# Transformer blocks with three attention variants, gated feed-forward layers and RMS norms

A Trainium2 kernel in raw Bass, and a series of changes to it. Each change is traced through the code, then its result is given.

The kernel runs one program on each of five engines and orders them by counting semaphores. Weight blocks are streamed into a four-slot buffer `raw`; Pool splits each into `w_hi` and `w_lo` (two slots), and PE multiplies high and low parts in three passes into eight PSUM banks, raising `block_done` per block. ACT evacuates banks, writes high parts into `a_hi` and squares chunks for the norms. DVE adds the squares, scales chunks through the four `tmp` slots and writes low parts into `a_lo`, sharing them with Pool for the splits in `POOL_LOWS`. Tables such as `START`, `LOW_AT`, `GROUP_AT` and `ADDED_AT` turn a phase and an index into the semaphore value to await.

## The inputs

The reference program's inputs, by name, type and shape:

~~~text
x: float32 [1, 512, 1024]
p: float32 [1, 1, 512, 256]
ln_pre_mix: float32 [1, 1024]
w_in: float32 [1, 1024, 2560]
sgu_ln_g: float32 [1, 128]
sgu_ln_b: float32 [1, 128]
w_spatial: float32 [1, 4, 128, 128]
b_spatial: float32 [1, 4, 128]
attn_out_norm: float32 [1, 512]
sgu_out_norm: float32 [1, 512]
w_out: float32 [1, 1024, 1024]
ln_post_mix: float32 [1, 1024]
ln_pre_ffn: float32 [1, 1024]
w_gate_up: float32 [1, 1024, 5632]
w_down: float32 [1, 2816, 1024]
ln_post_ffn: float32 [1, 1024]
w_pe_gate: float32 [1, 1024, 1024]
b_pe_gate: float32 [1, 1024]
w_pe_proj: float32 [1, 256, 1024]
c_2: float32 [1, 1024]
ada_w_2: float32 [2, 1024, 6144]
ada_b_2: float32 [2, 6144]
norm_mix_2: float32 [2, 1024]
norm_ffn_2: float32 [2, 1024]
sb_w_in_2: float32 [1, 1024, 3072]
sb_w_out_2: float32 [1, 1024, 1024]
dsa_w_in_2: float32 [1, 1024, 2760]
dsa_q_norm_2: float32 [1, 128]
dsa_k_norm_2: float32 [1, 128]
dsa_w_uv_2: float32 [1, 16, 128, 64]
dsa_w_out_2: float32 [1, 1024, 1024]
rel_bias_2: float32 [32, 16]
ffn_w_up_2: float32 [2, 1024, 5632]
ffn_conv_w_2: float32 [2, 3, 5632]
ffn_conv_b_2: float32 [2, 5632]
ffn_w_down_2: float32 [2, 2816, 1024]
~~~

## The kernel

This version passes the check below. Parts that the changes do not touch are left out, as marked.

~~~python
from contextlib import ExitStack
import math
import numpy as np
import concourse.bass as bass
from concourse import mybir
F32 = mybir.dt.float32
F32R = mybir.dt.float32r
BF16 = mybir.dt.bfloat16
U32 = mybir.dt.uint32
ACT = mybir.ActivationFunctionType
ALU = mybir.AluOpType
P = 128
S = 512
D = 1024
DC = D // P
TT = S // P
ATT = 512
A_HEADS, A_HD = 8, 64
GROUPS = 4
FF = 2816
FC = FF // P
PLE = 256
B_HEADS, B_HD = 16, 64
D_HEADS, D_LAT, D_V = 16, 128, 64
IDX_HEADS, IDX_DIM = 8, 64
TOPK = 128
BUCKETS, MAX_DIST = 32, 128
EPS = 1e-6
NEG = -1e30
TAKEN = -3e38
BLOCK = D
RAW = 4
SPLIT = 2
X_PARTS = 4
MOD = 6 * DC
SPAN = 640
ADA_STEP = 8
PHASES = [("z", 4), ("u", 4), ("q", 4), ("k", 4), ("v", 4), ("out1", 8), ("gu1", 2 * FC), ("down1", FC),
          ("pe_proj", 2), ("pe_gate", 8),
          ("bq", 8), ("bk", 8), ("bv", 8), ("out2", 8), ("gu2", 2 * FC), ("down2", FC),
          ("qi", 4), ("ki", 1), ("lat", 1), ("dq", 16), ("uv", 1), ("out3", 8), ("gu3", 2 * FC), ("down3", FC)]
START, _n = {}, 0
for _name, _count in PHASES:
    START[_name] = _n
    _n += _count
N_BLOCKS = _n
COUNT = dict(PHASES)
TILES = [("z", "act", 4), ("u", "act", 4), ("q", "act", 4), ("k", "act", 4), ("v", "act", 4), ("out1", "act", 8),
         ("gu1", "dve", 44), ("pe_proj", "act", 8), ("pe_gate", "act", 8), ("bq", "act", 8), ("bk", "act", 8),
         ("bv", "act", 8), ("out2", "x", 8), ("gu2", "dve", 44), ("qi", "act", 4), ("ki", "act", 1),
         ("lat", "act", 1), ("dq", "act", 16), ("uv", "act", 8), ("out3", "x", 8), ("gu3", "dve", 44)]
FREED, _t = {}, {"act": 0, "dve": 0, "x": 0}
for _name, _eng, _count in TILES:
# ... lines 54 to 56 left out
SPLITS = [("pre_mix", 8), ("sgu", 4), ("attn", 4), ("pre_ffn", 8), ("down1", FC), ("p", 2), ("pe_gate", 8), ("mix0", 8),
          ("battn", 8), ("ffn0", 8), ("down2", FC), ("mix1", 8), ("dattn", 8), ("ffn1", 8), ("down3", FC)]
SPLIT_AT, _n = {}, 0
for _name, _count in SPLITS:
    SPLIT_AT[_name] = _n
    _n += _count
POOL_LOWS = ["pre_mix", "pre_ffn", "mix0", "ffn0", "mix1", "ffn1"]
POOL_AT = {name: DC // 2 * n for n, name in enumerate(POOL_LOWS)}
LOW_AT, _n = {}, 0
for _name, _count in SPLITS:
    LOW_AT[_name] = _n
    _n += _count // 2 if _name in POOL_LOWS else _count
NORM_GROUPS = {"pre_mix": (8,), "sgu": (4,), "attn": (3, 1), "post_mix": (7, 1), "pre_ffn": (4, 3, 1),
               "post_ffn": (2, 2, 2, 1, 1), "mix0": (7, 1), "ffn0": (7, 1), "mix1": (2, 2, 2, 1, 1), "ffn1": (7, 1)}
NORM_INDEX = {name: n for n, name in enumerate(NORM_GROUPS)}
NORM_CHUNKS = {name: sum(groups) for name, groups in NORM_GROUPS.items()}
SQUARE_AT, GROUP_AT, ADDED_AT, _k, _g = {}, {}, {}, 0, 0
for _name, _groups in NORM_GROUPS.items():
    SQUARE_AT[_name], GROUP_AT[_name], ADDED_AT[_name] = _k, _g, _k - _g
    _k, _g = _k + sum(_groups), _g + len(_groups)
def square_place(name, c):
    before = 0
    for g, size in enumerate(NORM_GROUPS[name]):
        if c < before + size:
            return g, c - before, ADDED_AT[name] + c - g - 1
        before += size
X_AT = {"post_mix": 0, "post_ffn": 8, "pe_gate": 16, "out2": 24, "down2": 32, "out3": 40, "down3": 48}
T_AT = {"pre_mix": 0, "sgu": 8, "attn": 12, "pre_ffn": 16, "mix0": 24, "ffn0": 32, "mix1": 40, "ffn1": 48}
VECS = [("ln_pre_mix", 8), ("attn_out_norm", 4), ("sgu_out_norm", 4), ("ln_post_mix", 8), ("ln_pre_ffn", 8),
# ... lines 86 to 91 left out
N_VECS = _n
CONSTS = ["ident", "ones", "neg_ones", "neg_suffix", "upper", "causal", "strict"]
def two_blocks(nc, x_in, p_in, vecs_in, stream_in, ada_in, consts_in, bias_in, onehot_in, rel_in, wi_in,
               sgu_g_in, sgu_b_in, bs_in, ws_in, c_in, scratch, out):
    ctx = ExitStack()
    def sb(name, shape, dt=F32, stack=None):
        return (stack or ctx).enter_context(nc.sbuf_tensor(name, shape, dt))
    def sem(name):
        return ctx.enter_context(nc.semaphore(name))
    with ctx:
# ... lines 102 to 153 left out
        bank = [ctx.enter_context(nc.psum_tensor(f"bank{i}", [P, S], F32)) for i in range(8)]
# ... lines 155 to 163 left out
        def vec(name, c, n=1):
            return vecs[:, VEC[name] + c:VEC[name] + c + n]
        def mod(layer, which, c):
            return mods[:, layer * MOD + which * DC + c:layer * MOD + which * DC + c + 1]
        def f32(ap):
            return ap.bitcast(F32)
# ... lines 170 to 203 left out
        def freed(name, n):
            eng, before = FREED[name]
            if eng == "x":
                return x_ready, X_AT[name] + n
            return banks_free[eng], 4 + before[eng] + n
        def low_done(name, c):
            if name not in POOL_LOWS:
                return lo_ready, LOW_AT[name] + c + 1
            return (lo_pool_ready, POOL_AT[name] + c // 2 + 1) if c % 2 else (lo_ready, LOW_AT[name] + c // 2 + 1)
        def pe_begin(pe, name):
            before = FREED[name][1]
            pe.wait_ge(banks_free["act"], 4 + before["act"])
            pe.wait_ge(banks_free["dve"], 4 + before["dve"])
        def pe_three_passes(pe, o, lhs_hi, lhs_lo, rhs_hi, rhs_lo, start, stop, **kw):
            pe.matmul(o, lhs_hi, rhs_hi, start=start, stop=False, **kw)
            pe.matmul(o, lhs_hi, rhs_lo, start=False, stop=False, **kw)
            return pe.matmul(o, lhs_lo, rhs_hi, start=False, stop=stop, **kw)
        def pe_tile(pe, name, j, i, split=None, first_bank=0):
            s = (START[name] + j) % SPLIT
            pe.wait_ge(split_ready, START[name] + 1 + i)
            counter, value = freed(name, i - 3)
            pe.wait_ge(counter, value)
            order = (4, 5, 6, 7, 0, 1, 2, 3) if name == "out1" else range(DC)
            for n, k in enumerate(order):
                if split == "attn":
                    pe.wait_ge(*low_done("sgu" if n < 4 else "attn", n % 4))
                elif split is not None:
                    pe.wait_ge(*low_done(split, n))
                m = pe_three_passes(pe, bank[(j + first_bank) % 4][:], w_hi[:, s, k * P:(k + 1) * P], w_lo[:, s, k * P:(k + 1) * P],
                                    a_hi[:, k, :], a_lo[:, k, :], n == 0, n == DC - 1)
            m.then_inc(block_done, 1)
        def pe_tiles(pe, name, split=None):
            n = COUNT[name]
            pe_begin(pe, name)
            if split is not None:
                for j in range(4):
                    pe_tile(pe, name, j, j, split if j == 0 else None)
            done = 4 if split is not None else 0
            if (n - done) // 4 > 1:
                with pe.Fori(done // 4, n // 4) as r:
                    for j in range(4):
                        pe_tile(pe, name, j, r * 4 + j)
                done = n // 4 * 4
            for i in range(done, n):
                pe_tile(pe, name, i % 4, i)
        def pe_token_tiles(pe, name, halves=1):
            pe_begin(pe, name)
            for h in range(halves):
                for b in range(4):
                    i = 4 * h + b
                    s = (START[name] + i) % SPLIT
                    pe.wait_ge(split_ready, START[name] + i + 1)
                    for t in range(TT):
                        if h and b == 0:
                            pe.wait_ge(*freed(name, t + 1))
                        for k2 in range(2):
                            k = 2 * b + k2
                            hi, lo = w_hi[:, s, k2 * S:(k2 + 1) * S], w_lo[:, s, k2 * S:(k2 + 1) * S]
                            xh, xl = a_hi[:, k, t * P:(t + 1) * P], a_lo[:, k, t * P:(t + 1) * P]
                            if name == "z" and t == 0:
                                pe.wait_ge(*low_done("pre_mix", k))
                            m = pe_three_passes(pe, bank[t][:], xh, xl, hi, lo, k == 0, k == DC - 1)
                    m.then_inc(block_done, 1)
        def sum_columns(name):
            return (bank[0] if name in ("post_ffn", "mix1") else bank[4])[:, 0:TT]
        def pe_sum_group(pe, name, g):
            size, before = NORM_GROUPS[name][g], sum(NORM_GROUPS[name][:g])
            if size > 1:
                pe.wait_ge(sq_added, ADDED_AT[name] + before + size - g - 1)
            else:
                pe.wait_ge(sq_ready, SQUARE_AT[name] + before + 1)
            for t in range(TT):
                m = pe.matmul(sum_columns(name)[:, t:t + 1], square_sum[:, (GROUP_AT[name] + g) % 2, t * P:(t + 1) * P], ones[:, 0:1],
                              start=g == t == 0, stop=g == len(NORM_GROUPS[name]) - 1, skip_group_check=True)
            m.then_inc(group_used, 1)
        def pe_spread(pe, name):
            pe.wait_ge(diag_ready, NORM_INDEX[name] + 1)
            pe.matmul(rstd_bank[:], ones, diag[:].rearrange("p t i -> p (t i)"), start=True, stop=True).then_inc(rstd_ready, 1)
        def pe_norm(pe, name, first=0):
            for g in range(first, len(NORM_GROUPS[name])):
                pe_sum_group(pe, name, g)
            pe_spread(pe, name)
        def pe_down(pe, name, n, norm=None):
            def chunk(j, i, start=False, stop=False):
                hi, lo = (first_hi, first_lo) if start else (a_hi[:, j, :], a_lo[:, j, :])
                s = (START[name] + j) % SPLIT
                pe.wait_ge(split_ready, START[name] + 1 + i)
                pe.wait_ge(lo_ready, LOW_AT[name] + 1 + i)
                for c in (4, 5, 6, 7, 0, 1, 2, 3) if start else range(DC):
                    if start and c == 0:
                        pe_begin(pe, {"down1": "pe_proj", "down2": "qi", "down3": "end"}[name])
                    m = pe_three_passes(pe, bank[c][:], w_hi[:, s, c * P:(c + 1) * P], w_lo[:, s, c * P:(c + 1) * P],
                                        hi, lo, start, stop, skip_group_check=True)
                    if stop and c < DC - 1:
                        m.then_inc(down_done, 1)
                    elif c == (3 if start else DC - 1):
                        m.then_inc(block_done, 1)
                    if stop and norm and c in (5, 7):
                        pe_sum_group(pe, norm, c // 2 - 2)
            for j in range(4):
                chunk(j, j, start=j == 0)
            with pe.Fori(1, FC // 4) as r:
                for j in range(4):
                    chunk(j, r * 4 + j)
            for i in range(FC // 4 * 4, FC):
                chunk(i % 4, i, stop=i == FC - 1)
        def attention(name, heads):
            sems = {k: sem(f"{name}_{k}") for k in
                    ("scores", "scaled", "masked", "exp", "rden", "normed", "turned", "copied", "out", "evac")}
            units = [(h, i) for h in range(heads) for i in range(TT)]
            return sems, units
# ... lines 315 to 317 left out
        def out_bank(h):
            return bank[6 + (h // 2) % 2]
# ... lines 320 to 407 left out
        B_PLACE = [(0, 0), (1, 0), (2, 0), (1, 384)]
        B_COLS = [S, S, 256]
        B_ORDER = (1, 2, 0)
        B_TILES = {1: (1, 3), 2: (2,), 0: (0,)}
# ... lines 412 to 415 left out
        def b_bank(h, n):
            return bank[((0, 1, 2), (3, 5, 6))[h % 2][n]]
        def b_slice(flat, slots, h, n, cols=None, at=0):
            o = (h % slots) * 1280 + n * S + at
            return flat[:, o:o + (B_COLS[n] if cols is None else cols)]
        def soft_buf(h, n):
            return b_slice(y_flat, 3, h, n)
        def sp_high(h, n, cols=None, at=0):
            return b_slice(hi_flat, 2, h, n, cols, at)
        def sp_low(h, n, cols=None, at=0):
            return b_slice(lo_flat, 2, h, n, cols, at)
        def weight_buf(h, n, cols=None, at=0):
            return b_slice(bias_flat, 3, h, n, cols, at)
        def b_values(h, j):
            return (tmp, probs_t)[h // 8][:, j, P * (h % 8 // 2):P * (h % 8 // 2) + P]
        def pe_stick(pe):
            for step in range(B_HEADS + 2):
                if step < B_HEADS:
                    h = step
                    for n in B_ORDER:
                        if h >= 2:
                            pe.wait_ge(b_a, 3 * (h - 2) + B_ORDER.index(n) + 1)
                        for j in B_TILES[n]:
                            at = B_PLACE[j][1]
                            w = S - P * j
                            pe.matmul(b_bank(h, n)[:, at:at + w], big[:, 16 + h // 2, j * P:(j + 1) * P],
                                      big[:, h, j * P:S], start=j != 3, stop=True, skip_group_check=True)
                            m = pe.matmul(b_bank(h, n)[:, at:at + P], ident_b[:], strict_b[:], start=False, stop=True,
                                          skip_group_check=True)
                        m.then_inc(b_z, 1)
                if 1 <= step <= B_HEADS:
                    h = step - 1
                    for n in B_ORDER:
                        pe.wait_ge(b_lo, 3 * h + (3 if n == 0 else 2))
                        for j in B_TILES[n]:
                            at = B_PLACE[j][1]
                            for j2 in range(j, TT):
                                n2, at2 = B_PLACE[j2]
                                w = S - P * j2
                                for part in (sp_high, sp_low):
                                    m = pe.matmul(b_bank(h, n)[:, at + P * (j2 - j):at + P * (j2 - j) + w],
                                                  (neg_suffix_r if j2 == j else neg_ones_r)[:], part(h, n2, w, at2),
                                                  start=False, stop=True, skip_group_check=True)
                        m.then_inc(b_e, 1)
                if step >= 2:
                    h = step - 2
                    pe.wait_ge(b_a, 3 * (h + 1))
                    if h >= 2:
                        pe.wait_ge(b_evac, h - 1)
                    o = bank[(4, 7)[h % 2]]
                    for j in range(TT):
                        n, at = B_PLACE[j]
                        w = S - P * j
                        m = pe.matmul(o[:, P * j:S], b_values(h, j), weight_buf(h, n, w, at), start=j == 0, stop=j == TT - 1)
                    m.then_inc(b_out, 1)
# ... lines 471 to 486 left out
        def dve_low_of_bank(v, name, c, b):
            v.wait_ge(hi_ready, SPLIT_AT[name] + c + 1)
            v.tensor_tensor(a_lo[:, c, :], b[:], f32(a_hi[:, c, :]), ALU.subtract).then_inc(lo_ready, 1)
        def act_stick(a):
            for step in range(B_HEADS + 3):
# ... lines 492 to 511 left out
        def act_squares(a, name, srcs, waits):
            for c, src in enumerate(srcs):
                a.wait_ge(*waits(c))
                act_square(a, name, c, src)
# ... lines 516 to 527 left out
        def inverse_index(name):
            return NORM_INDEX[name] + 2 * (name == "ffn1")
        def act_rms(a, name):
            a.wait_ge(inverse_step, 5 * inverse_index(name) + 1)
            a.activation(rms[:, 0, :], rms[:, 1, :], ACT.Sqrt).then_inc(rms_ready, 1)
# ... lines 533 to 544 left out
        def dve_diag(v, name, add=True):
            s = NORM_INDEX[name]
            if add:
                dve_add_squares(v, name)
            v.wait_ge(group_used, GROUP_AT[name] + len(NORM_GROUPS[name]))
            dve_inverse(v, rms, sum_columns(name), P * NORM_CHUNKS[name], (rms_ready, s + 1), inverse_index(name))
            dve_write_diag(v).then_inc(diag_ready, 1)
            v.wait_ge(rstd_ready, s + 1)
        def dve_add_square(v, name, c):
            g, place, added = square_place(name, c)
            if place:
                v.wait_ge(sq_ready, SQUARE_AT[name] + c + 1)
                if place > 1:
                    v.wait_ge(sq_added, added)
                group = square_sum[:, (GROUP_AT[name] + g) % 2, :]
                v.tensor_tensor(group, group, squares[:, added % 2, :], ALU.add).then_inc(sq_added, 1)
        def dve_add_squares(v, name):
            for c in range(NORM_CHUNKS[name]):
                dve_add_square(v, name, c)
        def dve_write_diag(v):
            return v.tensor_tensor(diag[:], ident.unsqueeze(1).broadcast_to([P, TT, P]),
                                   rms[:, 1, :].unsqueeze(2).broadcast_to([P, TT, P]), ALU.mult)
        def write_low(e, sem_done, split, c, shift=None, first=0):
            e.wait_ge(hi_ready, SPLIT_AT[split] + c + 1)
            hi, lo = f32(a_hi[:, first + c, :]), a_lo[:, first + c, :]
            if shift is None:
                e.tensor_tensor(lo, tmp[:, c % 4, :], hi, ALU.subtract).then_inc(sem_done, 1)
            else:
                e.scalar_tensor_tensor(lo, tmp[:, c % 4, :], shift(c), hi, ALU.add, ALU.subtract).then_inc(sem_done, 1)
        def dve_scale_split(v, name, split, chunks, srcs, gain, shift=None, first=0):
            shared = split in POOL_LOWS
            for c in range(chunks + 1):
                if c < chunks:
                    if shared and c in (5, 7):
                        v.wait_ge(*low_done(split, c - 4))
                    v.scalar_tensor_tensor(tmp[:, c % 4, :], srcs(c), gain(c), rstd_bank[:], ALU.mult, ALU.mult).then_inc(scaled_ready, 1)
                if c >= 1 and not (shared and (c - 1) % 2):
                    write_low(v, lo_ready, split, c - 1, shift, first)
        def act_high(a, name, chunks, shift=None, first=0):
            for c in range(chunks):
                a.wait_ge(scaled_ready, T_AT[name] + c + 1)
                if shift is None:
                    a.activation(a_hi[:, first + c, :], tmp[:, c % 4, :], ACT.Copy).then_inc(hi_ready, 1)
                elif c % 2 == 0:
                    a.activation(a_hi[:, first + c, :], tmp[:, c % 4, :], ACT.Identity, bias=shift(c)).then_inc(hi_ready, 1)
                else:
                    a.activation(a_hi[:, first + c, :], tmp[:, c % 4, :], ACT.Identity, bias=shift(c))
                    a.activation(tmp[:, c % 4, :], tmp[:, c % 4, :], ACT.Identity, bias=shift(c)).then_inc(hi_ready, 1)
        first_hi, first_lo = lat_hi[:], lat_lo[:]
        def act_split_first_hidden(a, name):
            if name == "down1":
                a.wait_ge(*freed("gu1", 2))
            else:
                a.wait_ge(hidden_ready, 2 + FC * (name == "down3") + 1)
            a.activation(first_hi, big[:, 0, :], ACT.Copy).then_inc(hi_ready, 1)
        def dve_split_first_hidden(v, name):
            v.wait_ge(hi_ready, SPLIT_AT[name] + 1)
            v.tensor_tensor(first_lo, big[:, 0, :], f32(first_hi), ALU.subtract).then_inc(lo_ready, 1)
        def act_split_hidden(a, name):
            for t in range(1, FC):
# ... lines 605 to 613 left out
        def dve_split_hidden(v, name):
            for t in range(1, FC):
                v.wait_ge(hi_ready, SPLIT_AT[name] + t + 1)
                v.tensor_tensor(a_lo[:, t % 4, :], big[:, t, :], f32(a_hi[:, t % 4, :]), ALU.subtract).then_inc(lo_ready, 1)
        def wait_down(e, n, c):
            if c < DC - 1:
                e.wait_ge(down_done, (DC - 1) * n + c + 1)
            else:
                e.wait_ge(block_done, START[("down1", "down2", "down3")[n]] + FC)
# ... lines 623 to 631 left out
            def load(j, b):
                sp.wait_ge(split_ready, b - (RAW - 1))
                sp.dma_start(raw[:, j, :], stream_in[bass.ds(b, 1)].rearrange("o p n -> (o p) n")).then_inc(raw_landed[j], 16)
# ... lines 635 to 644 left out
        def _(pool):
            def split(j, s, b, turn, wait=True):
                pool.wait_ge(raw_landed[j], turn * 16 + 16)
                if wait:
                    pool.wait_ge(block_done, b - (SPLIT - 1))
                pool.sem_inc(split_begun, 1)
                pool.tensor_scalar(w_hi[:, s, :], raw[:, j, :], 1.0, 1.0, ALU.mult, ALU.mult).then_inc(high_ready, 1)
                pool.wait_ge(high_ready, b + 1)
                pool.tensor_tensor(w_lo[:, s, :], raw[:, j, :], f32(w_hi[:, s, :]), ALU.subtract).then_inc(split_ready, 1)
            def pool_lows(name):
                for c in range(1, DC, 2):
                    write_low(pool, lo_pool_ready, name, c)
            def split_stream(first, end):
                turns = (end - first) // RAW
                with pool.Fori(0, turns) as r:
                    for j in range(first, first + RAW):
                        split(j % RAW, j % SPLIT, r * RAW + j, r + j // RAW)
                for b in range(first + turns * RAW, end):
                    split(b % RAW, b % SPLIT, b, b // RAW)
            pool.memset(big[64:P, 0:A_HEADS:2, :], 0.0).then_inc(zeroed, 1)
            pool.wait_ge(zeroed, 1)
            pool.memset(big[0:64, 1:A_HEADS:2, :], 0.0).then_inc(zeroed, 1)
            pool.wait_ge(zeroed, 2)
            for b in range(SPLIT):
                split(b, b, b, 0, wait=False)
            pool_lows("pre_mix")
            split_stream(SPLIT, START["gu1"] + SPLIT)
            pool_lows("pre_ffn")
            split_stream(START["gu1"] + SPLIT, START["bq"] + SPLIT)
            pool.wait_ge(x_ready, X_AT["pe_gate"] + DC)
            pool.wait_ge(split_ready, START["bq"] + SPLIT)
            pool.memset(big[64:P, 0:B_HEADS:2, :], 0.0).then_inc(zeroed, 1)
            pool.wait_ge(zeroed, 3)
            pool.memset(big[0:64, 1:B_HEADS:2, :], 0.0).then_inc(zeroed, 1)
            pool.wait_ge(zeroed, 4)
            pool_lows("mix0")
            split_stream(START["bq"] + SPLIT, START["out2"] + SPLIT)
            for h in range(B_HEADS):
                for n in (1, 2, 0):
                    pool.wait_ge(b_hi, 3 * h + (1, 2, 0).index(n) + 1)
                    if h >= 2 and n == 1:
                        pool.wait_ge(b_e, 3 * (h - 1))
                    pool.tensor_tensor(sp_low(h, n), soft_buf(h, n), f32(sp_high(h, n)), ALU.subtract).then_inc(b_lo, 1)
            split_stream(START["out2"] + SPLIT, START["gu2"] + SPLIT)
            pool_lows("ffn0")
            split_stream(START["gu2"] + SPLIT, START["qi"] + SPLIT)
# ... lines 691 to 695 left out
        def _(pe):
            pe.wait_ge(masks_ready, 4)
            pe_norm(pe, "pre_mix")
            pe.wait_ge(onehot_landed, 32)
            big_flat = big[:].rearrange("p c s -> p (c s)")
# ... lines 701 to 704 left out
            pe_token_tiles(pe, "z")
            pe_tiles(pe, "u")
            pe_tiles(pe, "q")
            pe.wait_ge(z_normed, 2 * 16 + TT)
            pe.wait_ge(ws_masked, 1)
            for g in range(GROUPS):
# ... lines 711 to 715 left out
                m.then_inc(mixed_ready, 1)
            pe_tiles(pe, "k")
            pe_token_tiles(pe, "v")
            pe_norm(pe, "sgu")
            pe.wait_ge(*freed("v", 4))
            pe.wait_ge(mixed_step, 4)
            pe.wait_ge(zeroed, 2)
            pe_attention(pe, a_sems, a_units,
                         lambda h, i: big[:, h, i * P:(i + 1) * P],
                         lambda h, cols: big[:, 16 + h // 2, 0:cols],
                         lambda h, j: big[:, 8 + j, h * A_HD:(h + 1) * A_HD],
                         lambda u: y[:, u % 4, :], None, lambda c: (a_sems["evac"], c + 1))
            pe_norm(pe, "attn")
            pe_tiles(pe, "out1", "attn")
            pe_norm(pe, "post_mix")
            pe_norm(pe, "pre_ffn")
            pe_tiles(pe, "gu1", "pre_ffn")
            pe_down(pe, "down1", 0, norm="post_ffn")
            for g in range(2, 5):
                pe_sum_group(pe, "post_ffn", g)
            pe.wait_ge(down_taken, 8)
            pe.wait_ge(inverse_step, 5 * NORM_INDEX["post_ffn"] + 1)
            pe_begin(pe, "pe_proj")
            pe.wait_ge(*low_done("p", 1))
            for b in range(2):
                s = (START["pe_proj"] + b) % SPLIT
                pe.wait_ge(split_ready, START["pe_proj"] + b + 1)
                for t in range(4):
                    pe.wait_ge(*freed("pe_proj", 4 * b + t - 3))
                    for k in range(2):
                        o = (2 * t + k) * P
                        m = pe_three_passes(pe, bank[t][:], w_hi[:, s, o:o + P], w_lo[:, s, o:o + P],
                                            a_hi[:, 4 + k, :], a_lo[:, 4 + k, :], k == 0, k == 1)
                    m.then_inc(*((pe_ready, 1) if t < 3 else (block_done, 1)))
                    if b == 0 and t == 1:
                        pe_spread(pe, "post_ffn")
            pe_tiles(pe, "pe_gate", "pe_gate")
            pe_norm(pe, "mix0")
            pe_tiles(pe, "bq", "mix0")
            pe_tiles(pe, "bk")
            pe_token_tiles(pe, "bv", 2)
            pe.wait_ge(*freed("bv", 8))
            pe.wait_ge(zeroed, 4)
            pe_stick(pe)
            pe_tiles(pe, "out2", "battn")
            pe_norm(pe, "ffn0")
            pe_tiles(pe, "gu2", "ffn0")
            pe_down(pe, "down2", 1, norm="mix1")
            pe_norm(pe, "mix1", 2)
            pe_tiles(pe, "qi", "mix1")
            pe_tiles(pe, "ki")
            pe.wait_ge(wi_split, 2)
            for t in range(TT):
                for k in range(DC):
                    m = pe_three_passes(pe, bank[7][:, t * 8:(t + 1) * 8], a_hi[:, k, t * P:(t + 1) * P],
# ... lines 771 to 788 left out
            pe_begin(pe, "lat")
            pe_tile(pe, "lat", 0, 0)
            for i in range(D_HEADS):
                pe_tile(pe, "dq", i % 4, i, first_bank=1)
                if i == 1:
                    pe.wait_ge(k_diag_ready, 1)
# ... lines 795 to 813 left out
            pe.wait_ge(k_scaled, 1)
            pe.wait_ge(inverse_step, 5 * 10 + 1)
            pe_attention(pe, d_sems, d_units,
                         lambda h, i: big[:, h, i * P:(i + 1) * P],
                         lambda h, cols: k_lat[:, 0:cols],
                         lambda h, j: big[:, 16 + 2 * j + h // 8, 64 * (h % 8):64 * (h % 8) + 64],
                         lambda u: probs_t[:, u % 4, :],
                         lambda i, cols: not_selected[:, i, 0:cols],
                         lambda c: low_done("dattn", c), read="scaled")
            pe_tiles(pe, "out3", "dattn")
            pe_norm(pe, "ffn1")
            pe_tiles(pe, "gu3", "ffn1")
            pe_down(pe, "down3", 2)
        def act_tile(a, name, n, b, dst, func=ACT.Copy, **kw):
            a.wait_ge(block_done, b + 1)
            a.activation(dst, bank[n % 4][:], func, **kw).then_inc(banks_free["act"], 1)
        def act_query_pair(a, name, c, scale):
            a.wait_ge(block_done, START[name] + c + 1)
            for half in range(2):
                rows = slice(64 * half, 64 * half + 64)
                m = a.activation(big[rows, 2 * c + half, :], bank[c % 4][rows, :], ACT.Copy, scale=scale)
            m.then_inc(banks_free["act"], 1)
        def ada_load(a, n, m):
            a.dma_start(y_flat[:, m * D:(m + 1) * D], ada_in[bass.ds(n, 1)].rearrange("o p k -> (o p) k")).then_inc(ada_landed[m], 16)
        def act_conv(a, layer):
            phase = "gu2" if layer == 0 else "gu3"
            a.preload_act_table(ACT.Silu)
            def turn(r, split=False):
                for jj in range(2):
                    a.wait_ge(hidden_ready, layer * FC + jj + 1 + 2 * r)
                    for g in range(2):
                        n = 2 * jj + g
                        col = VEC["conv"] + (layer * FC + jj) * 8 + 4 * g
                        a.wait_ge(block_done, START[phase] + n + 1 + 4 * r)
                        a.activation(tmp[:, n, :], bank[n][:], ACT.Identity, bias=vecs[:, bass.ds(r * 16 + (col + 3), 1)],
                                     scale=vecs[:, bass.ds(r * 16 + (col + 2), 1)]).then_inc(conv_base, 1)
                    counter, value = freed(phase, 2 * jj + 1)
                    a.wait_ge(counter, value + 4 * r)
                    a.activation(tmp[:, 2 * jj, :], tmp[:, 2 * jj, :], ACT.Silu).then_inc(silu_ready, 1)
                    if split and jj == 0:
                        act_split_first_hidden(a, "down2" if layer == 0 else "down3")
            with a.Fori(0, FC // 2 - 1) as r:
                turn(r)
            turn(FC // 2 - 1, split=True)
        def act_x_square(a, name, update, c):
            a.wait_ge(x_ready, X_AT[update] + c + 1)
            act_square(a, name, c, x[:, c, :])
        def act_x_squares(a, name, update):
            act_squares(a, name, [x[:, c, :] for c in range(DC)], lambda c: (x_ready, X_AT[update] + c + 1))
        def act_stream_squares(a, name, n, tile_ready, done):
            for c in range(DC):
                tile_ready(c)
                b = bank[c % n][:]
                act_square(a, name, c, b)
                a.activation(y[:, c, :], b, ACT.Copy).then_inc(done, 1)
        @block.scalar
        def _(a):
# ... lines 871 to 918 left out
            def a_evacuate(a, c):
                a.activation(big[:, c, :], bank[6 + c % 2][:], ACT.Copy).then_inc(a_sems["evac"], 1)
# ... lines 921 to 923 left out
            act_high(a, "attn", 4)
            act_stream_squares(a, "post_mix", 4, lambda c: a.wait_ge(block_done, START["out1"] + c + 1), banks_free["act"])
            act_rms(a, "post_mix")
            act_x_squares(a, "pre_ffn", "post_mix")
            act_rms(a, "pre_ffn")
            act_high(a, "pre_ffn", DC)
            a.preload_act_table(ACT.Silu)
            def silu_turn(r, split=False):
                for jj in range(2):
                    for m in range(4):
# ... lines 934 to 958 left out
            for c in range(DC):
                if c >= 4:
                    a.wait_ge(x_ready, X_AT["pe_gate"] + c - 3)
                act_tile(a, "pe_gate", c, START["pe_gate"] + c, tmp[:, c % 4, :], ACT.Sigmoid, bias=vec("b_pe_gate", c))
                if c:
# ... lines 964 to 1009 left out
            def index_relu(n):
                cols = P * (2 + n // IDX_HEADS)
                a.wait_ge(index_ready, n + 1)
                if n >= 4:
                    a.wait_ge(index_added, n - 3)
                a.activation(probs_t[:, n % 4, 0:cols], bank[(4, 6)[n % 2]][:, 0:cols], ACT.Relu).then_inc(relu_ready, 1)
# ... lines 1016 to 1033 left out
            def d_evacuate(a, c):
                a.activation(a_hi[:, c, :], bank[6 + c % 2][:], ACT.Copy).then_inc(hi_ready, 1)
# ... lines 1036 to 1042 left out
            act_split_hidden(a, "down3")
        def dve_post_norm(v, name, n, norm=None):
            g = "ln_" + name
            for c in range(DC + 1):
                if c < DC:
                    v.scalar_tensor_tensor(tmp[:, c % 4, :], y[:, c, :], vec(g, c), rstd_bank[:], ALU.mult, ALU.mult).then_inc(post_step, 1)
                if c >= 1:
                    v.wait_ge(post_step, DC * n + c)
                    v.tensor_tensor(x[:, c - 1, :], x[:, c - 1, :], tmp[:, (c - 1) % 4, :], ALU.add).then_inc(x_ready, 1)
                if norm and c >= 2:
                    dve_add_square(v, norm, c - 2)
            if norm:
                dve_add_square(v, norm, DC - 1)
        def dve_ada(v, n, m, part):
            w = y_flat[:, m * D:(m + 1) * D]
            v.tensor_tensor_reduce(w, w, cond[:], 1.0, 0.0, ALU.mult, ALU.add, ada_part[:, part:part + 1]).then_inc(ada_done, 1)
        def dve_conv(v, layer):
            phase = "gu2" if layer == 0 else "gu3"
            def turn(r, split=False):
                for jj in range(2):
                    for g in range(2):
                        n = 2 * jj + g
                        col = VEC["conv"] + (layer * FC + jj) * 8 + 4 * g
                        v.wait_ge(conv_base, layer * 2 * FC + n + 1 + 4 * r)
                        v.scalar_tensor_tensor(tmp[:, n, 1:S], bank[n][:, 0:S - 1], vecs[:, bass.ds(r * 16 + (col + 1), 1)],
                                               tmp[:, n, 1:S], ALU.mult, ALU.add).then_inc(conv_step, 1)
                        v.wait_ge(conv_step, layer * 2 * FC + n + 1 + 4 * r)
                        v.scalar_tensor_tensor(tmp[:, n, 2:S], bank[n][:, 0:S - 2], vecs[:, bass.ds(r * 16 + col, 1)],
                                               tmp[:, n, 2:S], ALU.mult, ALU.add).then_inc(banks_free["dve"], 1)
                    counter, value = freed(phase, 2 * jj + 2)
                    v.wait_ge(counter, value + 4 * r)
                    v.wait_ge(silu_ready, FC + layer * FC + jj + 1 + 2 * r)
                    v.tensor_tensor(big[:, bass.ds(r * 2 + jj, 1), :].rearrange("p o s -> p (o s)"), tmp[:, 2 * jj, :],
                                    tmp[:, 2 * jj + 1, :], ALU.mult).then_inc(hidden_ready, 1)
                    if split and jj == 0:
                        dve_split_first_hidden(v, "down2" if layer == 0 else "down3")
            with v.Fori(0, FC // 2 - 1) as r:
                turn(r)
            turn(FC // 2 - 1, split=True)
        def dve_residual(v, update, layer, which, ready, n, norm=None):
            for c in range(DC):
                ready(c)
                v.scalar_tensor_tensor(x[:, c, :], bank[c % n][:], mod(layer, which, c), x[:, c, :], ALU.mult,
                                       ALU.add).then_inc(x_ready, 1)
                if norm and c:
                    dve_add_square(v, norm, c - 1)
            if norm:
                dve_add_square(v, norm, DC - 1)
        @block.vector
        def _(v):
            v.wait_ge(consts_landed, 16)
            v.tensor_copy(ident_b[:], ident).then_inc(masks_ready, 1)
            v.tensor_copy(strict_b[:], strict).then_inc(masks_ready, 1)
            v.tensor_copy(neg_ones_r[:], neg_ones).then_inc(masks_ready, 1)
            v.tensor_copy(neg_suffix_r[:], neg_suffix).then_inc(masks_ready, 1)
            dve_diag(v, "pre_mix")
            v.wait_ge(vecs_landed, 16)
            dve_scale_split(v, "pre_mix", "pre_mix", DC, lambda c: x[:, c, :], lambda c: vec("ln_pre_mix", c))
            v.wait_ge(rows_landed, 64)
            v.tensor_tensor(ws[:], ws[:], upper.unsqueeze(1).broadcast_to([P, GROUPS, P]), ALU.mult).then_inc(ws_masked, 1)
# ... lines 1103 to 1140 left out
            dve_diag(v, "sgu")
            v.wait_ge(block_done, START["out1"])
            dve_scale_split(v, "sgu", "sgu", 4, lambda c: big[:, 12 + c, :], lambda c: vec("sgu_out_norm", c), first=4)
            v.wait_ge(bias_landed, 16)
# ... lines 1145 to 1150 left out
            dve_scale_split(v, "pre_ffn", "pre_ffn", DC, lambda c: x[:, c, :], lambda c: vec("ln_pre_ffn", c))
            def product_turn(r, split=False):
                for jj in range(2):
                    v.wait_ge(silu_ready, jj + 1 + 2 * r)
# ... lines 1155 to 1179 left out
            for k in range(2):
                v.wait_ge(hi_ready, SPLIT_AT["p"] + k + 1)
                v.tensor_tensor(a_lo[:, 4 + k, :], big[:, 22 + k, :], f32(a_hi[:, 4 + k, :]), ALU.subtract).then_inc(lo_ready, 1)
            dve_diag(v, "post_ffn")
            dve_post_norm(v, "post_ffn", 1)
            for c in range(DC):
                v.wait_ge(hi_ready, SPLIT_AT["pe_gate"] + c + 1)
                v.tensor_tensor(a_lo[:, c, :], x[:, c, :], f32(a_hi[:, c, :]), ALU.subtract).then_inc(lo_ready, 1)
            for c in range(DC):
                v.wait_ge(*freed("pe_gate", c + 1))
                v.tensor_tensor(tmp[:, c % 4, :], tmp[:, c % 4, :], big[:, c, :], ALU.mult).then_inc(gate_step, 1)
                v.wait_ge(gate_step, c + 1)
# ... lines 1192 to 1199 left out
            for c in range(DC):
                v.wait_ge(hi_ready, SPLIT_AT["battn"] + c + 1)
                v.tensor_tensor(a_lo[:, c, :], big[:, 2 * c, :], f32(a_hi[:, c, :]), ALU.subtract).then_inc(lo_ready, 1)
            dve_residual(v, "out2", 0, 2, lambda c: v.wait_ge(block_done, START["out2"] + c + 1), 4, "ffn0")
            dve_diag(v, "ffn0", add=False)
            dve_scale_split(v, "ffn0", "ffn0", DC, lambda c: x[:, c, :], lambda c: gains[:, 1, c:c + 1], lambda c: mod(0, 3, c))
# ... lines 1206 to 1213 left out
            v.tensor_tensor(wi_lo[:].rearrange("p k h -> p (k h)"), wi_raw[:], f32(wi_hi[:]).rearrange("p k h -> p (k h)"),
                            ALU.subtract).then_inc(wi_split, 1)
            v.wait_ge(*low_done("mix1", DC - 1))
            v.memset(tmp[64:P, 2, :], 0.0).then_inc(index_init, 1)
            v.memset(tmp[0:64, 3, :], 0.0).then_inc(index_init, 1)
# ... lines 1219 to 1267 left out
            dve_attention(v, d_sems, d_units, lambda h, cols: (y if h < 8 else bias)[:, h % 8, cols - 1::-1], n_stat // 2,
                          low=lambda v, c: dve_low_of_bank(v, "dattn", c, bank[6 + c % 2]),
                          scaled=True)
            dve_residual(v, "out3", 1, 2, lambda c: v.wait_ge(block_done, START["out3"] + c + 1), 4, "ffn1")
            dve_diag(v, "ffn1", add=False)
            dve_scale_split(v, "ffn1", "ffn1", DC, lambda c: x[:, c, :], lambda c: gains[:, 3, c:c + 1], lambda c: mod(1, 3, c))
# ... lines 1274 to 1299 left out
def tile_blocks(w):
    k, n = w.shape
    return w.reshape(k // P, P, n // P, P).transpose(2, 1, 0, 3).reshape(n // P, P, k)
def token_blocks(w):
    k, n = w.shape
    return w.reshape(k // 256, 2, P, n // S, S).transpose(3, 0, 2, 1, 4).reshape(-1, P, BLOCK)
def chunked(v):
    return v.reshape(-1, P).T
def pair_blocks(w):
    n = w.shape[1] // 2
    return np.stack([tile_blocks(w[:, :n]), tile_blocks(w[:, n:])], axis=1).reshape(-1, P, BLOCK)
# ... lines 1311 to 1332 left out
def vectors(a):
    conv_w = a["ffn_conv_w_2"].reshape(2, 3, 2, FC, P)
    conv_b = a["ffn_conv_b_2"].reshape(2, 1, 2, FC, P)
    conv = np.concatenate([conv_w, conv_b], axis=1).transpose(4, 0, 3, 2, 1).reshape(P, -1)
    parts = [conv if name == "conv" else chunked(a[name]) for name, _ in VECS]
    return np.concatenate(parts, axis=1)
def feature_major(t, n):
    return t.reshape(S, n, P).transpose(2, 1, 0)
def kernel(**inputs):
# ... lines 1342 to 1364 left out
    args = [nc.dram_tensor(k, v.shape, F32, kind="ExternalInput").ap() for k, v in arrays.items()]
    scratch = nc.dram_tensor("rel_rows", (D_HEADS, SPAN), F32, kind="Internal").ap()
    out = nc.dram_tensor("out", (P, DC, S), F32, kind="ExternalOutput").ap()
# ... lines 1368 to 1372 left out
~~~

## The check

Each version is built for the chip and then run in the instruction-level simulator with its race detector on. The run must end, and the outputs must be finite and agree with the reference within bounds. A version can fail by a data race (a PSUM bank conflict among them), a semaphore race, a deadlock, NaN or inf, wrong values, a read of memory that it has not written, or a refusal by the build. The simulator fills memory that was never written with NaN and refuses most reads of bytes that still belong to an earlier tile.

## Change 1, to the kernel above

~~~diff
--- before.py
+++ after.py
@@ -66,7 +66,7 @@
 for _name, _count in SPLITS:
     LOW_AT[_name] = _n
     _n += _count // 2 if _name in POOL_LOWS else _count
-NORM_GROUPS = {"pre_mix": (8,), "sgu": (4,), "attn": (3, 1), "post_mix": (7, 1), "pre_ffn": (4, 3, 1),
+NORM_GROUPS = {"pre_mix": (7, 1), "sgu": (4,), "attn": (3, 1), "post_mix": (7, 1), "pre_ffn": (2, 2, 2, 1, 1),
                "post_ffn": (2, 2, 2, 1, 1), "mix0": (7, 1), "ffn0": (7, 1), "mix1": (2, 2, 2, 1, 1), "ffn1": (7, 1)}
 NORM_INDEX = {name: n for n, name in enumerate(NORM_GROUPS)}
 NORM_CHUNKS = {name: sum(groups) for name, groups in NORM_GROUPS.items()}
~~~

The change regroups the squares of `pre_mix` from one group of eight to seven and one, and those of `pre_ffn` from three groups to five. Two things are to be checked: whether writers and readers of `square_sum` and `squares` still agree on slots once `GROUP_AT` and `ADDED_AT` shift, and whether every `sq_added`, `sq_ready` and `group_used` threshold equals a count its producers reach.

`GROUP_AT` now numbers the groups `pre_mix` 0 and 1, `sgu` 2, `attn` 3, `post_mix` 5, `pre_ffn` 7 to 11, `post_ffn` 12. `dve_add_square` adds into `square_sum` slot `(GROUP_AT[name] + g) % 2`, and `pe_sum_group` reads by the same expression. The number from `square_place` that picks the `squares` slot runs without gaps: 0 to 5 in `pre_mix`, 17 to 19 in `pre_ffn`. Every printed call of `act_square` names a norm and a chunk, never a slot. Every start after `pre_mix` shifts by 1 or 3, which swaps the two slots. The body of `act_square` is left out, but the kernel above already runs (7, 1) and (2, 2, 2, 1, 1) through it from even and from odd starts: `post_mix` from 4, `ffn1` from 23, `mix1` from 18, `post_ffn` from 9.

In `pre_mix` chunks 1 to 6 are added, and PE waits for 0 + 7 - 1 = 6, then for `sq_ready` 8. `ADDED_AT["sgu"]` is 8 - 2 = 6. In `pre_ffn` chunks 1, 3 and 5 lift `sq_added` from 17 to 18, 19 and 20, the three values awaited; the single groups wait for `sq_ready` 31 and 32. `ADDED_AT["post_ffn"]` is 32 - 12 = 20.

Each `pe_sum_group` raises `group_used` once, which gives `dve_diag` its 2 for `pre_mix` and 7 + 5 = 12 for `pre_ffn`. Every threshold equals a reached count.

Verdict: it passes the check.

Result: the version passed the check.

## Change 2, on top of change 1

~~~diff
--- before.py
+++ after.py
@@ -66,7 +66,7 @@
 for _name, _count in SPLITS:
     LOW_AT[_name] = _n
     _n += _count // 2 if _name in POOL_LOWS else _count
-NORM_GROUPS = {"pre_mix": (7, 1), "sgu": (4,), "attn": (3, 1), "post_mix": (7, 1), "pre_ffn": (2, 2, 2, 1, 1),
+NORM_GROUPS = {"pre_mix": (8,), "sgu": (4,), "attn": (3, 1), "post_mix": (7, 1), "pre_ffn": (2, 2, 2, 1, 1),
                "post_ffn": (2, 2, 2, 1, 1), "mix0": (7, 1), "ffn0": (7, 1), "mix1": (2, 2, 2, 1, 1), "ffn1": (7, 1)}
 NORM_INDEX = {name: n for n, name in enumerate(NORM_GROUPS)}
 NORM_CHUNKS = {name: sum(groups) for name, groups in NORM_GROUPS.items()}
@@ -218,7 +218,7 @@
             pe.matmul(o, lhs_hi, rhs_hi, start=start, stop=False, **kw)
             pe.matmul(o, lhs_hi, rhs_lo, start=False, stop=False, **kw)
             return pe.matmul(o, lhs_lo, rhs_hi, start=False, stop=stop, **kw)
-        def pe_tile(pe, name, j, i, split=None, first_bank=0):
+        def pe_tile(pe, name, j, i, split=None, first_bank=0, norm=None):
             s = (START[name] + j) % SPLIT
             pe.wait_ge(split_ready, START[name] + 1 + i)
             counter, value = freed(name, i - 3)
@@ -229,10 +229,12 @@
                     pe.wait_ge(*low_done("sgu" if n < 4 else "attn", n % 4))
                 elif split is not None:
                     pe.wait_ge(*low_done(split, n))
+                if norm and n == DC - 2:
+                    pe_sum_group(pe, norm, 0)
                 m = pe_three_passes(pe, bank[(j + first_bank) % 4][:], w_hi[:, s, k * P:(k + 1) * P], w_lo[:, s, k * P:(k + 1) * P],
                                     a_hi[:, k, :], a_lo[:, k, :], n == 0, n == DC - 1)
             m.then_inc(block_done, 1)
-        def pe_tiles(pe, name, split=None):
+        def pe_tiles(pe, name, split=None, norm=None):
             n = COUNT[name]
             pe_begin(pe, name)
             if split is not None:
@@ -245,7 +247,7 @@
                         pe_tile(pe, name, j, r * 4 + j)
                 done = n // 4 * 4
             for i in range(done, n):
-                pe_tile(pe, name, i % 4, i)
+                pe_tile(pe, name, i % 4, i, norm=norm if i == n - 1 else None)
         def pe_token_tiles(pe, name, halves=1):
             pe_begin(pe, name)
             for h in range(halves):
@@ -578,7 +580,7 @@
                     if shared and c in (5, 7):
                         v.wait_ge(*low_done(split, c - 4))
                     v.scalar_tensor_tensor(tmp[:, c % 4, :], srcs(c), gain(c), rstd_bank[:], ALU.mult, ALU.mult).then_inc(scaled_ready, 1)
-                if c >= 1 and not (shared and (c - 1) % 2):
+                if c >= 1 and not (shared and c % 2 == 0):
                     write_low(v, lo_ready, split, c - 1, shift, first)
         def act_high(a, name, chunks, shift=None, first=0):
             for c in range(chunks):
@@ -726,8 +728,8 @@
                          lambda h, j: big[:, 8 + j, h * A_HD:(h + 1) * A_HD],
                          lambda u: y[:, u % 4, :], None, lambda c: (a_sems["evac"], c + 1))
             pe_norm(pe, "attn")
-            pe_tiles(pe, "out1", "attn")
-            pe_norm(pe, "post_mix")
+            pe_tiles(pe, "out1", "attn", norm="post_mix")
+            pe_norm(pe, "post_mix", 1)
             pe_norm(pe, "pre_ffn")
             pe_tiles(pe, "gu1", "pre_ffn")
             pe_down(pe, "down1", 0, norm="post_ffn")
@@ -757,8 +759,8 @@
             pe.wait_ge(*freed("bv", 8))
             pe.wait_ge(zeroed, 4)
             pe_stick(pe)
-            pe_tiles(pe, "out2", "battn")
-            pe_norm(pe, "ffn0")
+            pe_tiles(pe, "out2", "battn", norm="ffn0")
+            pe_norm(pe, "ffn0", 1)
             pe_tiles(pe, "gu2", "ffn0")
             pe_down(pe, "down2", 1, norm="mix1")
             pe_norm(pe, "mix1", 2)
@@ -820,8 +822,8 @@
                          lambda u: probs_t[:, u % 4, :],
                          lambda i, cols: not_selected[:, i, 0:cols],
                          lambda c: low_done("dattn", c), read="scaled")
-            pe_tiles(pe, "out3", "dattn")
-            pe_norm(pe, "ffn1")
+            pe_tiles(pe, "out3", "dattn", norm="ffn1")
+            pe_norm(pe, "ffn1", 1)
             pe_tiles(pe, "gu3", "ffn1")
             pe_down(pe, "down3", 2)
         def act_tile(a, name, n, b, dst, func=ACT.Copy, **kw):
@@ -1080,7 +1082,10 @@
                 turn(r)
             turn(FC // 2 - 1, split=True)
         def dve_residual(v, update, layer, which, ready, n, norm=None):
+            slow = n == 4
             for c in range(DC):
+                if norm and c and slow:
+                    dve_add_square(v, norm, c - 1)
                 ready(c)
                 v.scalar_tensor_tensor(x[:, c, :], bank[c % n][:], mod(layer, which, c), x[:, c, :], ALU.mult,
                                        ALU.add).then_inc(x_ready, 1)
~~~

The change restores `pre_mix` to one group, moves the first square-sum group of three norms into the last tile of `out1`, `out2` and `out3`, rewrites a parity test, and adds an earlier `dve_add_square` call to `dve_residual`. Two things are to be checked: whether `pe_sum_group` inside that tile waits only on work independent of its `block_done`, and whether `dve_residual` adds each chunk's square exactly once.

`ADDED_AT["ffn0"]` is 30, so the sum inside tile 7 of `out2` waits for `sq_added` 36. The new call in `dve_residual` puts the addition of chunk 6 before `ready(7)`, behind `ready(6)`, which needs only tile 6. For `out1`, `act_stream_squares` squares chunk `c` after `START["out1"] + c + 1`, so chunk 6 needs tile 6 too. No wait there closes on tile 7's own `block_done`.

`out2` passes `n` as 4, so `slow` is true, yet `if norm and c:` after the update still stands. For every `c` from 1 to 7 chunk `c - 1` is handed to `dve_add_square` twice. Chunk 0 has place 0 and does nothing. At `c` = 2 chunk 1 has place 1, so `if place > 1` skips the `sq_added` wait and both additions wait only for `sq_ready` 48 + 2 = 50. That square follows the update of chunk 1, ahead of both additions, and `ready(2)` awaits PE's tile 2, which does not wait for the first addition.

The second addition's read of `square_sum` is unordered after the first one's write: a data race. The doubled square would also falsify the norm on a chip.

Verdict: it fails with a data race.

Result: the version failed with a data race.

~~~text
RaceCondition: Single-core race (core 0)
READ(square_sum) without proper synchronization with prior op WRITE(square_sum) which is DVE instruction #789, but this READ is only synchronized with DVE instructions through #788.
Prior Instruction I-10517 : DVE TensorTensor wait:S[sq_ready]>=50 out=[dt.float32@square_sum_set:[[1024, 128], [1, 512]]] in=[dt.float32@square_sum_set:[[1024, 128], [1, 512]], dt.float32@squares_set:[[1024, 128], [1, 512]]] op=AluOpType.add  update:S[sq_added]++1
Current Instruction I-10521 : DVE TensorTensor wait:S[sq_ready]>=50 out=[dt.float32@square_sum_set:[[1024, 128], [1, 512]]] in=[dt.float32@square_sum_set:[[1024, 128], [1, 512]], dt.float32@squares_set:[[1024, 128], [1, 512]]] op=AluOpType.add  update:S[sq_added]++1
~~~

## Change 3, to the kernel above

~~~diff
--- before.py
+++ after.py
@@ -66,7 +66,7 @@
 for _name, _count in SPLITS:
     LOW_AT[_name] = _n
     _n += _count // 2 if _name in POOL_LOWS else _count
-NORM_GROUPS = {"pre_mix": (8,), "sgu": (4,), "attn": (3, 1), "post_mix": (7, 1), "pre_ffn": (4, 3, 1),
+NORM_GROUPS = {"pre_mix": (8,), "sgu": (4,), "attn": (3, 1), "post_mix": (7, 1), "pre_ffn": (2, 2, 2, 1, 1),
                "post_ffn": (2, 2, 2, 1, 1), "mix0": (7, 1), "ffn0": (7, 1), "mix1": (2, 2, 2, 1, 1), "ffn1": (7, 1)}
 NORM_INDEX = {name: n for n, name in enumerate(NORM_GROUPS)}
 NORM_CHUNKS = {name: sum(groups) for name, groups in NORM_GROUPS.items()}
@@ -218,7 +218,7 @@
             pe.matmul(o, lhs_hi, rhs_hi, start=start, stop=False, **kw)
             pe.matmul(o, lhs_hi, rhs_lo, start=False, stop=False, **kw)
             return pe.matmul(o, lhs_lo, rhs_hi, start=False, stop=stop, **kw)
-        def pe_tile(pe, name, j, i, split=None, first_bank=0):
+        def pe_tile(pe, name, j, i, split=None, first_bank=0, norm=None):
             s = (START[name] + j) % SPLIT
             pe.wait_ge(split_ready, START[name] + 1 + i)
             counter, value = freed(name, i - 3)
@@ -229,10 +229,12 @@
                     pe.wait_ge(*low_done("sgu" if n < 4 else "attn", n % 4))
                 elif split is not None:
                     pe.wait_ge(*low_done(split, n))
+                if norm and n == DC - 2:
+                    pe_sum_group(pe, norm, 0)
                 m = pe_three_passes(pe, bank[(j + first_bank) % 4][:], w_hi[:, s, k * P:(k + 1) * P], w_lo[:, s, k * P:(k + 1) * P],
                                     a_hi[:, k, :], a_lo[:, k, :], n == 0, n == DC - 1)
             m.then_inc(block_done, 1)
-        def pe_tiles(pe, name, split=None):
+        def pe_tiles(pe, name, split=None, norm=None):
             n = COUNT[name]
             pe_begin(pe, name)
             if split is not None:
@@ -245,7 +247,7 @@
                         pe_tile(pe, name, j, r * 4 + j)
                 done = n // 4 * 4
             for i in range(done, n):
-                pe_tile(pe, name, i % 4, i)
+                pe_tile(pe, name, i % 4, i, norm=norm if i == n - 1 else None)
         def pe_token_tiles(pe, name, halves=1):
             pe_begin(pe, name)
             for h in range(halves):
@@ -578,7 +580,7 @@
                     if shared and c in (5, 7):
                         v.wait_ge(*low_done(split, c - 4))
                     v.scalar_tensor_tensor(tmp[:, c % 4, :], srcs(c), gain(c), rstd_bank[:], ALU.mult, ALU.mult).then_inc(scaled_ready, 1)
-                if c >= 1 and not (shared and (c - 1) % 2):
+                if c >= 1 and not (shared and c % 2 == 0):
                     write_low(v, lo_ready, split, c - 1, shift, first)
         def act_high(a, name, chunks, shift=None, first=0):
             for c in range(chunks):
@@ -726,8 +728,8 @@
                          lambda h, j: big[:, 8 + j, h * A_HD:(h + 1) * A_HD],
                          lambda u: y[:, u % 4, :], None, lambda c: (a_sems["evac"], c + 1))
             pe_norm(pe, "attn")
-            pe_tiles(pe, "out1", "attn")
-            pe_norm(pe, "post_mix")
+            pe_tiles(pe, "out1", "attn", norm="post_mix")
+            pe_norm(pe, "post_mix", 1)
             pe_norm(pe, "pre_ffn")
             pe_tiles(pe, "gu1", "pre_ffn")
             pe_down(pe, "down1", 0, norm="post_ffn")
@@ -757,8 +759,8 @@
             pe.wait_ge(*freed("bv", 8))
             pe.wait_ge(zeroed, 4)
             pe_stick(pe)
-            pe_tiles(pe, "out2", "battn")
-            pe_norm(pe, "ffn0")
+            pe_tiles(pe, "out2", "battn", norm="ffn0")
+            pe_norm(pe, "ffn0", 1)
             pe_tiles(pe, "gu2", "ffn0")
             pe_down(pe, "down2", 1, norm="mix1")
             pe_norm(pe, "mix1", 2)
@@ -820,8 +822,8 @@
                          lambda u: probs_t[:, u % 4, :],
                          lambda i, cols: not_selected[:, i, 0:cols],
                          lambda c: low_done("dattn", c), read="scaled")
-            pe_tiles(pe, "out3", "dattn")
-            pe_norm(pe, "ffn1")
+            pe_tiles(pe, "out3", "dattn", norm="ffn1")
+            pe_norm(pe, "ffn1", 1)
             pe_tiles(pe, "gu3", "ffn1")
             pe_down(pe, "down3", 2)
         def act_tile(a, name, n, b, dst, func=ACT.Copy, **kw):
@@ -1080,11 +1082,14 @@
                 turn(r)
             turn(FC // 2 - 1, split=True)
         def dve_residual(v, update, layer, which, ready, n, norm=None):
+            slow = n == 4
             for c in range(DC):
+                if norm and c and slow:
+                    dve_add_square(v, norm, c - 1)
                 ready(c)
                 v.scalar_tensor_tensor(x[:, c, :], bank[c % n][:], mod(layer, which, c), x[:, c, :], ALU.mult,
                                        ALU.add).then_inc(x_ready, 1)
-                if norm and c:
+                if norm and c and not slow:
                     dve_add_square(v, norm, c - 1)
             if norm:
                 dve_add_square(v, norm, DC - 1)
~~~

The change splits `pre_ffn` into five groups, issues the first square-sum group of three norms inside the last `out1`, `out2` and `out3` tile, and has `dve_residual` add squares before `ready(c)` when `n == 4`. Two things are to be checked: whether the seven squares that `pe_sum_group` awaits are added without that tile's `block_done`, and whether the rewritten parity test in `dve_scale_split` selects the chunks `pool_lows` omits.

`pre_ffn` adds chunks 1, 3 and 5, lifting `sq_added` from 18 to 21, and `ADDED_AT["ffn0"]` becomes 30. Tile 7 of `out2` waits for 36, the additions of chunks 1 to 6. `slow` is true, so at `c` = 7 `dve_add_square` takes chunk 6 before `ready(7)`. It needs `sq_added` 35 and `sq_ready` 55; the printed helpers that square `x`, `act_x_square` and `act_x_squares`, both tie that square to `x_ready` 31, the update behind `ready(6)`. `not slow` leaves one call per chunk. `out3` uses the same lines, with 39 + 6 = 45. For `out1`, `act_stream_squares` needs tile 6 for chunk 6. Tile 7's `block_done` is in none of these chains. The sum starts in `bank[4]` while tile 7 accumulates in `bank[3]`; by the Trainium skill's PSUM page a starting matmul clears bits only in its own bank.

For a shared split `c % 2 == 0` skips even `c`, so DVE writes at 1, 3, 5, 7 the lows 0, 2, 4, 6. `pool_lows` runs `range(1, DC, 2)`, chunks 1, 3, 5, 7. The four DVE lows match the `_count // 2` in `LOW_AT`.

Verdict: it passes the check.

Result: the version passed the check.

## Change 4, on top of change 3

~~~diff
--- before.py
+++ after.py
@@ -66,7 +66,7 @@
 for _name, _count in SPLITS:
     LOW_AT[_name] = _n
     _n += _count // 2 if _name in POOL_LOWS else _count
-NORM_GROUPS = {"pre_mix": (8,), "sgu": (4,), "attn": (3, 1), "post_mix": (7, 1), "pre_ffn": (2, 2, 2, 1, 1),
+NORM_GROUPS = {"pre_mix": (8,), "sgu": (4,), "attn": (3, 1), "post_mix": (7, 1), "pre_ffn": (4, 3, 1),
                "post_ffn": (2, 2, 2, 1, 1), "mix0": (7, 1), "ffn0": (7, 1), "mix1": (2, 2, 2, 1, 1), "ffn1": (7, 1)}
 NORM_INDEX = {name: n for n, name in enumerate(NORM_GROUPS)}
 NORM_CHUNKS = {name: sum(groups) for name, groups in NORM_GROUPS.items()}
~~~

The change returns the squares of `pre_ffn` from five groups to three, of four, three and one chunks, leaving the sums inside projection tiles in place. Two things are to be checked: whether the `square_sum` and `squares` slots of later norms still match between writer and reader after `GROUP_AT` and `ADDED_AT` move, and whether the `sq_added` counts awaited by `pe_sum_group` inside the `out2` and `out3` tiles remain reachable.

`GROUP_AT` of `post_ffn`, `mix0`, `ffn0`, `mix1` and `ffn1` moves from 11, 16, 18, 20, 25 to 9, 14, 16, 18, 23, and `ADDED_AT` from 21, 24, 30, 36, 39 to 23, 26, 32, 38, 41. The slots are `(GROUP_AT[name] + g) % 2` and `added % 2`. Every shift is exactly two, so each later norm keeps the slots it had in the version it starts from. In `pre_ffn` DVE adds chunks 1 to 3 into slot 0 and chunks 5 and 6 into slot 1; PE awaits `sq_added` 21 and 23, then `sq_ready` 32 for the lone chunk.

Inside tile 7 of `out2` PE awaits 32 + 6 = 38. At `c` = 7 DVE adds chunk 6 before `ready(7)`; it needs `sq_added` 37 and `sq_ready` 55, and the update of chunk 6 stands behind tile 6's `block_done`. Six additions give 38, which is also `ADDED_AT["mix1"]`.

The three additions of `mix1` give 41. In `out3` PE awaits 41 + 6 = 47, reached by chunk 6 with `sq_ready` 71, again before `ready(7)`. Both counts are reachable without tile 7.

Verdict: it passes the check.

Result: the version passed the check.
